# A change to a kernel

A Trainium2 kernel in raw Bass. Each change is traced through the code before it is run; then its result is given, and at the end why.

## The inputs

From the reference program:

~~~python
D_MODEL = 1024
BATCH = 1
SEQ = 512
DEPTH = 1
PLE_DIM = 256
ATTN_HEADS = 8
ATTN_HEAD_DIM = 64
ATTN_WIDTH = ATTN_HEADS * ATTN_HEAD_DIM
Q_BLOCK = 128
CONV_WIDTH = ATTN_WIDTH
CONV_K = 3
N_BRANCH = 2
PEER_HEADS = 8
PEER_NKEYS = 128
PEER_N_EXPERTS = PEER_NKEYS * PEER_NKEYS
PEER_QDIM = 256
PEER_HALF = PEER_QDIM // 2
PEER_TOPK = 16
TOKEN_CHUNK = 128
EPS = 1e-6
IN_SIZES = [ATTN_WIDTH, ATTN_WIDTH, ATTN_WIDTH, ATTN_HEADS,
            CONV_WIDTH, CONV_WIDTH, CONV_WIDTH, D_MODEL, D_MODEL]
IN_TOTAL = sum(IN_SIZES)
IN_SPLITS = np.cumsum(IN_SIZES)[:-1].tolist()
kernel_name = "fox_shortconv_peer_hybrid"
_drawn_inputs = setup_inputs
def setup_inputs(seed: int = 0) -> dict:
    key = jax.random.key(seed)
    ks = jax.random.split(key, 20)
    D = D_MODEL
    f32 = jnp.float32
    nrm = lambda k, shape, s: jax.random.normal(k, shape, f32) * s
    return {
        "x": nrm(ks[0], (BATCH, SEQ, D), 1.0),
        "p": nrm(ks[1], (DEPTH, BATCH, SEQ, PLE_DIM), 1.0),
        "g_mix": 1.0 + nrm(ks[2], (DEPTH, D), 0.02),
        "w_in": nrm(ks[3], (DEPTH, D, IN_TOTAL), D ** -0.5),
        "b_f": jax.random.uniform(ks[4], (DEPTH, ATTN_HEADS), f32, 1.0, 6.0),
        "conv_w": nrm(ks[5], (DEPTH, CONV_K, CONV_WIDTH), CONV_K ** -0.5),
        "w_branch": nrm(ks[6], (DEPTH, N_BRANCH, ATTN_WIDTH, D), ATTN_WIDTH ** -0.5),
        "w_out": nrm(ks[7], (DEPTH, D, D), D ** -0.5),
        "g_ffn": 1.0 + nrm(ks[8], (DEPTH, D), 0.02),
        "w_peer_q": nrm(ks[9], (DEPTH, D, PEER_HEADS, PEER_QDIM), D ** -0.5),
        "peer_k1": nrm(ks[10], (DEPTH, PEER_HEADS, PEER_NKEYS, PEER_HALF), PEER_HALF ** -0.5),
        "peer_k2": nrm(ks[11], (DEPTH, PEER_HEADS, PEER_NKEYS, PEER_HALF), PEER_HALF ** -0.5),
        "peer_u": nrm(ks[12], (DEPTH, PEER_N_EXPERTS, D), D ** -0.5),
        "peer_v": nrm(ks[13], (DEPTH, PEER_N_EXPERTS, D), PEER_HEADS ** -0.5),
        "g_ple": 1.0 + nrm(ks[14], (DEPTH, D), 0.02),
        "w_ple_gate": nrm(ks[15], (DEPTH, D, D), D ** -0.5),
        "w_ple_proj": nrm(ks[16], (DEPTH, PLE_DIM, D), PLE_DIM ** -0.5),
        "g_final": 1.0 + nrm(ks[17], (D,), 0.02),
    }
def setup_inputs(seed=0):
    import zlib
    import numpy as np
    out = dict(_drawn_inputs(seed))
    spreads = {}
    factors = {'g_ple': 42.925, 'g_final': 8.249}
    for name, (base, spread) in spreads.items():
        noise = np.random.default_rng([zlib.crc32(name.encode()), seed]).standard_normal(out[name].shape)
        drawn = base * np.exp(spread * noise) if base else spread * noise
        out[name] = __import__('jax').numpy.asarray(drawn.astype(out[name].dtype))
    for name, factor in factors.items():
        out[name] = (out[name] * factor).astype(out[name].dtype)
    return out
~~~

## The kernel

This version passes the check below. Parts that the changes do not touch are left out, as marked.

~~~python
from contextlib import ExitStack
import concourse.bass as bass
from concourse import mybir
F32 = mybir.dt.float32
F32R = mybir.dt.float32r
BF16 = mybir.dt.bfloat16
U32 = mybir.dt.uint32
ALU = mybir.AluOpType
ACT = mybir.ActivationFunctionType
AX = mybir.AxisListType
P = 128
T = 512
TT = T // P
D = 1024
DC = D // P
HEADS = 8
PAIRS = HEADS // 2
HD = 64
CW = 512
CC = CW // P
TAPS = 3
PH = 8
NK = 128
TOPK = 16
HK = PH * TOPK
EPS = 1e-6
MASKED = -3.0e38
UW = 1024
U_V = 0
U_MIX = U_V + 4
N_MIX = 5 * PAIRS
U_MERGE = U_MIX + N_MIX
N_MERGE = 3 * DC
U_OUT = U_MERGE + N_MERGE
U_PQ = U_OUT + DC
N_PQ = 2 * PH
U_DENSE = U_PQ + N_PQ
GB = 8
GROUPS = NK // GB
EARLY = GROUPS - 1
DENSE = T - P
IN_BUFS = 8
IN_LAG = 4
LEAD = 4
LOW_LAG = 1
POOL_U = 5
PACE = 3.95
TAIL_U = 18
LAST = 4
RING = 8
TILE_ORDER = (1, 2, 3, 0)
BATCH = 16
BATCHES = HK // BATCH
ROWS = 8
ROW_LAG = 5
U_V0 = U_DENSE + NK
U_PLE = U_DENSE + 2 * NK
U_GATE = U_PLE + 3
N_UNITS = U_GATE + DC
END_ORDER = (1, 2, 0, 3)
RAW = 4
SL = 8
MIX = ["q", "k"]
for _i in range(PAIRS):
    MIX += ["C", "x"] + (["q", "k"] if _i < PAIRS - 1 else []) + ["B"]
PAIR_CHUNKS = [36, 36, 40, 32]
AHEAD = 6
def pair_share(pair, s):
    start, n = sum(PAIR_CHUNKS[:pair]), PAIR_CHUNKS[pair]
    ahead = AHEAD if pair == 0 else 0
    def before(s):
        return start if s == 0 else start + ahead + (n - ahead) * s // (2 * TT)
    return range(before(s), before(s + 1))
GT = 32
CH = T // GT
ZERO = 1024
ZEROS = NK * DENSE // ZERO
HEAD_ORDER = [(0, 0), (0, 1), (0, 2), (0, 3), (1, 0), (0, 4), (1, 1), (0, 5), (1, 2), (0, 6)]
HEAD_ORDER += [(2, 0), (1, 3), (0, 7), (2, 1), (1, 4), (2, 2), (1, 5), (2, 3), (1, 6), (2, 4), (1, 7), (2, 5), (2, 6), (2, 7)]
def pace(i):
    return 6 + (i * 4 // 13 if i < 160 else 49 + (i - 160) * 2 // 7)
def picks_at(step):
    return [k for k in range(HK) if (k // 2 if k < BATCH else BATCH // 2 + (k - BATCH) * 7 // 8) == step]
def rows_at(step):
    return [k for k in range(HK) if BATCH // 2 + k * 7 // 8 == step]
def batch_at(step):
    return [b for b in range(BATCHES) if BATCH // 2 + 3 + BATCH * 7 // 8 * b == step]
def low_by_dve(n):
    return n >= U_DENSE + POOL_U + SL
def lows_before(n, by_dve):
    return sum(low_by_dve(k) == by_dve for k in range(n))
EXP_AT = (3, 16, 32, 48)
def peer_block_kernel(nc, xT, pT, stream, w_f, b_f, conv_w, gains, keysT, gate_dram, gelu_dram, outT):
    ctx = ExitStack()
    with ctx:
        def sb(name, shape, dt, where=ctx):
            return where.enter_context(nc.sbuf_tensor(name, shape, dt))
        score_dram = nc.dram_tensor("score_dram", (NK, P, T), F32, kind="Internal").ap()
        gates = nc.dram_tensor("gates", (P, NK, DENSE), F32, kind="Internal").ap()
        def sem(name):
            return ctx.enter_context(nc.semaphore(name))
        x = sb("x", [P, DC, T], F32)
        tokens = ExitStack()
        hh = sb("hh", [P, DC, T], F32R, tokens)
        hl = sb("hl", [P, DC, T], F32R, tokens)
# ... lines 106 to 108 left out
        wh = sb("wh", [P, SL, UW], F32R)
        wl = sb("wl", [P, SL, UW], F32R)
        ones = sb("ones", [P, P], F32)
        mean_w = sb("mean_w", [P, 1], F32)
        eps = sb("eps", [P, 1], F32)
        factor = sb("factor", [P, TT], F32)
# ... lines 115 to 117 left out
        gain = sb("gain", [P, 4, DC], F32)
# ... lines 119 to 121 left out
        sq = sb("sq", [P, 2, T], F32, mix)
        hf = sb("hf", [P, 2, T], F32, mix)
# ... lines 124 to 128 left out
        v_sb = sb("v_sb", [P, TT, CW], F32, att)
# ... lines 130 to 138 left out
        wf = sb("wf", [P, DC, HEADS], F32, att)
        wf_h = sb("wf_h", [P, DC, HEADS], F32R, att)
        wf_l = sb("wf_l", [P, DC, HEADS], F32R, att)
# ... lines 142 to 172 left out
        spare = sb("spare", [P, 2 * TT + 1], F32)
# ... lines 174 to 214 left out
        pairs = [ctx.enter_context(nc.psum_tensor(f"pair{b}", [P, D], F32)) for b in range(4)]
        psum = [pairs[b // 2][:, b % 2 * T:(b % 2 + 1) * T] for b in range(8)]
        x_in = [sem(f"x_in{i}") for i in range(4)]
        const_in = sem("const_in")
        keys_in = sem("keys_in")
        raw_in = [sem(f"raw_in{i}") for i in range(RAW)]
        hi_done = sem("hi_done")
        lo_done = sem("lo_done")
        unit_used = sem("unit_used")
        consts = sem("consts")
        consts2 = sem("consts2")
        sq_ready = sem("sq_ready")
        sq_used = sem("sq_used")
        sum_ready = sem("sum_ready")
        std_ready = sem("std_ready")
        diag_ready = sem("diag_ready")
        row_ready = sem("row_ready")
        hf_ready = sem("hf_ready")
        hh_ready = sem("hh_ready")
        h_ready = sem("h_ready")
        v_out = sem("v_out")
        f_ready = sem("f_ready")
        f_out = sem("f_out")
        f_turned = sem("f_turned")
        f_abs = sem("f_abs")
        f_exp = sem("f_exp")
        f_ln = sem("f_ln")
        logf_ready = sem("logf_ready")
        cum_ready = sem("cum_ready")
        cum_out = sem("cum_out")
        aug_in = [sem(f"aug_in{i}") for i in range(2)]
        mix_act = sem("mix_act")
        mix_dve = sem("mix_dve")
# ... lines 248 to 309 left out
        wf_split = sem("wf_split")
# ... lines 311 to 316 left out
        def by_act(m):
            return sum(k in "qkC" for k in MIX[:m])
        def by_dve(m):
            return sum(k in "xB" for k in MIX[:m])
        def wait_mix_out(eng, m):
            if MIX[m] in "qkC":
                eng.wait_ge(mix_act, by_act(m) + 1)
            else:
                eng.wait_ge(mix_dve, by_dve(m) + 1)
        def wait_low(eng, n):
            if low_by_dve(n):
                eng.wait_ge(low_own, lows_before(n + 1, True))
            else:
                eng.wait_ge(lo_done, lows_before(n + 1, False))
        @block.sync
        def _(sp):
            for i in range(4):
                sp.dma_start(x[:, 2 * i:2 * i + 2, :], xT[2 * i:2 * i + 2].rearrange("c p t -> p c t")).then_inc(x_in[i], 16)
            def load_block(b):
                if b >= IN_BUFS:
                    sp.wait_ge(w_done, b - IN_BUFS + 1)
                elif b == 0:
                    for r in range(TT - 1):
                        sp.wait_ge(scattered[r], 16 * HK)
                sp.wait_ge(score_kept[b % 4], 16 * (b // 4 + 1))
                sp.dma_start(score_in[:, b % IN_BUFS, :], score_dram[b, :, P:]).then_inc(score_back[b % IN_BUFS], 16)
                sp.dma_start(gate[:, b % IN_BUFS, :], gates[:, b, :]).then_inc(gate_in[b % IN_BUFS], 16)
            gates_flat = gates.rearrange("b a t -> b (a t)")
            def clear_gates(i):
                if i == 0:
                    sp.wait_ge(zero_set, 1)
                sp.dma_start(gates_flat[:, ZERO * i:ZERO * (i + 1)], zeros[:]).then_inc(zero_out, 16)
            for n in range(N_UNITS):
                m = n - U_V0
                for i in range(ZEROS):
                    if U_PQ + 9 + i // 2 == n:
                        clear_gates(i)
                if 0 <= m - IN_LAG < NK:
                    load_block(m - IN_LAG)
                if n >= RAW:
                    wait_low(sp, n - RAW)
                if n == U_PLE:
                    sp.dma_start(raw[:, n % RAW, :].rearrange("p (k t) -> p k t", k=2), pT).then_inc(raw_in[n % RAW], 16)
                elif U_PLE < n < U_GATE:
                    sp.dma_start(raw[:, n % RAW, :], stream[U_PLE + 5 * (n - U_PLE - 1)]).then_inc(raw_in[n % RAW], 16)
                elif n >= U_GATE:
                    half, kk = divmod(n - U_GATE, 4)
                    first = U_PLE + 5 * half + 1
                    part = stream[first:first + 4, :, 2 * P * kk:2 * P * (kk + 1)]
                    sp.dma_start(raw[:, n % RAW, :].rearrange("p (j w) -> p j w", j=4),
                                 part.rearrange("j p w -> p j w")).then_inc(raw_in[n % RAW], 16)
                else:
                    sp.dma_start(raw[:, n % RAW, :], stream[n]).then_inc(raw_in[n % RAW], 16)
            for i, tile in enumerate(END_ORDER):
                for half in range(2):
                    k = 2 * i + half
                    sp.wait_ge(out_ready, k + 1)
                    sp.dma_start(outT[4 * half:4 * (half + 1), :, tile * P:(tile + 1) * P].rearrange("c p t -> p c t"),
                                 outb[:, k % 4, :].rearrange("p (c t) -> p c t", c=4)).then_inc(stored[k % 4], 16)
            for i in range(4):
                sp.wait_ge(stored[i], 32)
        @block.gpsimd
        def _(pool):
            nc.gpsimd.memset(mean_w[:], 1.0 / D).then_inc(consts, 1)
            nc.gpsimd.memset(ones[:], 1.0).then_inc(consts, 1)
            nc.gpsimd.memset(eps[:], EPS).then_inc(consts, 1)
            nc.gpsimd.memset(ident[:], 0.0).then_inc(consts, 1)
            nc.gpsimd.memset(tri[:], 1.0).then_inc(consts, 1)
            nc.gpsimd.memset(mask[:], 0.0).then_inc(consts, 1)
            pool.wait_ge(consts, 6)
            nc.gpsimd.affine_select(out=ident[:], in_=ident[:], compare_op=ALU.not_equal, fill=1.0, base=0,
                                    pattern=[[-1, P]], channel_multiplier=1).then_inc(consts2, 1)
# ... lines 389 to 392 left out
            nc.gpsimd.iota(iota_nk[:], pattern=[[1, NK]], base=0, channel_multiplier=0,
                           allow_small_or_imprecise_dtypes=True).then_inc(consts2, 1)
            nc.gpsimd.iota(iota_k[:], pattern=[[1, TOPK]], base=0, channel_multiplier=0,
                           allow_small_or_imprecise_dtypes=True).then_inc(consts2, 1)
            nc.gpsimd.iota(token[:], pattern=[[P, TT]], base=0, channel_multiplier=1,
                           allow_small_or_imprecise_dtypes=True).then_inc(consts2, 1)
            def low(n):
                if low_by_dve(n):
                    return
                pool.wait_ge(hi_done, n + 1)
                nc.gpsimd.tensor_tensor(wl[:, n % SL, :], raw[:, n % RAW, :], wh[:, n % SL, :].bitcast(F32),
                                        ALU.subtract).then_inc(lo_done, 1)
            gate_list = gates.rearrange("b a t -> (b a t)").unsqueeze(1)
            def scatter(i):
# ... lines 407 to 413 left out
                if i == 0 or pace(i) > pace(i - 1):
                    pool.wait_ge(unit_used, U_DENSE + pace(i))
                k = TOPK * h + i % TOPK
                nc.gpsimd.indirect_dma_start(gate_list, bass.IndirectOffsetOnAxis(ap=gate_at[:, r, k:k + 1], axis=0),
                                             gate_val[:, r, k:k + 1], None).then_inc(scattered[r], 16)
            for n in range(U_PQ + SL):
                low(n)
            pool.wait_ge(unit_used, U_PQ)
            nc.gpsimd.memset(zeros[:], 0.0).then_inc(zero_set, 1)
            for n in range(U_PQ + SL, U_DENSE + SL):
# ... lines 424 to 430 left out
            def pick(k):
                nc.gpsimd.indirect_dma_start(picked[:, k:k + 1], None, score_list,
                                             bass.IndirectOffsetOnAxis(ap=score_at[:, k:k + 1], axis=0)).then_inc(picks_in[k // BATCH], 16)
            def fetch_row(k):
                if k >= ROWS:
                    pool.wait_ge(row_added, k - ROWS + 1)
                nc.gpsimd.indirect_dma_start(rows[:, k % ROWS, :], None, row_list,
                                             bass.IndirectOffsetOnAxis(ap=row_at[:, k:k + 1], axis=0)).then_inc(rows_in[k % ROWS], 16)
            pool.wait_ge(pick_ready, 2)
            pool.wait_ge(unit_used, U_V0)
            for i in range(4):
                pool.wait_ge(score_kept[i], 16 * (NK // 4))
            for step in range(NK):
                if step >= 1:
                    pool.wait_ge(unit_used, U_V0 + step)
                for k in picks_at(step):
                    pick(k)
# ... lines 448 to 450 left out
        def _(pe):
            def three(out, ah, al, bh, bl, start, stop):
                nc.tensor.matmul(out, ah, bh, start=start, stop=False)
                nc.tensor.matmul(out, ah, bl, start=False, stop=False)
                return nc.tensor.matmul(out, al, bh, start=False, stop=stop)
            def w(part, n, c):
                return part[:, n % SL, c * P:(c + 1) * P]
            def project(n, bank, c0=0, c1=DC):
                for c in range(c0, c1):
                    if c == 0:
                        wait_low(pe, n)
                    last = three(psum[bank][:], w(wh, n, c), w(wl, n, c), hh[:, c, :], hl[:, c, :], c == 0, c == DC - 1)
                if c1 == DC:
                    last.then_inc(unit_used, 1)
                return last
            def project_pair(n, bank, chunks_ready, before):
                wait_low(pe, n + 1)
                for c in range(DC):
                    pe.wait_ge(chunks_ready, before + c + 1)
                    for k in range(2):
                        last = three(psum[bank + k][:], w(wh, n + k, c), w(wl, n + k, c), hh[:, c, :], hl[:, c, :],
                                     c == 0, c == DC - 1)
                        if c == DC - 1:
                            last.then_inc(unit_used, 1)
            def norm_sums(k):
                pe.wait_ge(sq_used, DC * (k + 1))
                for tt in range(TT):
                    last = nc.tensor.matmul(psum[6][:, tt:tt + 1], rstd[:, tt * P:(tt + 1) * P], mean_w[:], start=True, stop=True)
                last.then_inc(sum_ready, 1)
                for tt in range(TT):
                    cols = slice(tt * P, (tt + 1) * P)
                    pe.wait_ge(diag_ready, TT * k + tt + 1)
                    last = nc.tensor.matmul(psum[7][:, cols], ones[:], rstd[:, cols], start=True, stop=True)
                last.then_inc(row_ready, 1)
            pe.wait_ge(consts2, 6)
            norm_sums(0)
            pe.wait_ge(wf_split, 1)
            for j in range(4):
                wait_low(pe, U_V + j)
                for c in (2 * j, 2 * j + 1):
                    pe.wait_ge(h_ready, c + 1)
                    for tt in range(TT):
                        cols = slice(tt * P, (tt + 1) * P)
                        wc = slice((c % 2) * CW, (c % 2 + 1) * CW)
                        last = three(psum[tt][:], hh[:, c, cols], hl[:, c, cols], wh[:, U_V + j, wc], wl[:, U_V + j, wc],
                                     c == 0, c == DC - 1)
                last.then_inc(unit_used, 1)
            for c in range(DC):
                last = three(psum[4][0:HEADS, :], wf_h[:, c, :], wf_l[:, c, :], hh[:, c, :], hl[:, c, :], c == 0, c == DC - 1)
            last.then_inc(f_ready, 1)
            pe.wait_ge(v_out, 1)
            project(U_MIX, 0)
            pe.wait_ge(f_out, 1)
            for tt in range(TT):
                last = nc.tensor.transpose(psum[5][:, tt * HEADS:(tt + 1) * HEADS], f_row[:, tt * P:(tt + 1) * P],
                                           ident[0:HEADS, 0:HEADS])
            last.then_inc(f_turned, 1)
            project(U_MIX + 1, 1)
            pe.wait_ge(logf_ready, 1)
            for j in range(TT):
                last = nc.tensor.matmul(psum[5][0:HEADS, j * P:T], logf[:, j, :], tri[:, 0:T - j * P],
                                        start=j == 0, stop=j == TT - 1)
            last.then_inc(cum_ready, 1)
            def rows(e):
                return slice(0, HD + 2) if e == 0 else slice(0, P)
            def transposes(g):
                e, qi = (g // TT) % 2, g % TT
                pe.wait_ge(probs_ready, g + 1)
                if g >= 1:
                    pe.wait_ge(pT_out, g)
                for kj in range(qi + 1):
                    last = nc.tensor.transpose(psum[5][:, kj * P:(kj + 1) * P], probs[g % 3][:, kj * P:(kj + 1) * P], ident[:])
                last.then_inc(pT_ready, 1)
            def values(g):
                pair, e, qi = g // (2 * TT), (g // TT) % 2, g % TT
                pe.wait_ge(pT_out, g + 1)
                if g % (2 * TT) == 0 and pair >= 2:
                    pe.wait_ge(pair_out, pair - 1)
                head = 2 * pair + e
                for kj in range(qi + 1):
                    last = nc.tensor.matmul(psum[6 + pair % 2][HD * e:HD * (e + 1), qi * P:(qi + 1) * P],
                                            v_sb[:, kj, head * HD:(head + 1) * HD], probsT[:, kj * P:(kj + 1) * P],
                                            start=kj == 0, stop=kj == qi)
                last.then_inc(pv_done, 1)
            for pair in range(PAIRS):
                for s in range(2 * TT):
# ... lines 537 to 548 left out
                    nc.tensor.matmul(psum[3 + g % 2][:, 0:(qi + 1) * P], qa[rows(e), pair % 2, e, qi * P:(qi + 1) * P],
                                     ka[rows(e), pair % 2, e, 0:(qi + 1) * P], start=True, stop=True).then_inc(logits_ready, 1)
                    if g >= 2:
                        transposes(g - 2)
# ... lines 553 to 564 left out
            for dc in range(DC):
# ... lines 566 to 574 left out
                for br, bh, bl in ((1, conv_h, conv_l), (0, attn_h, attn_l)):
                    if dc == 0 and br == 0:
                        pe.wait_ge(pair_out, PAIRS)
                    for c in range(CC):
                        last = three(psum[b + 2 + br][:], w(wh, n + 2, br * CC + c), w(wl, n + 2, br * CC + c),
                                     bh[:, c, :], bl[:, c, :], c == 0, c == CC - 1)
                last.then_inc(unit_used, 1)
            pe.wait_ge(mg_out, DC - 1)
            project_pair(U_OUT, 0, ml_ready, 0)
            for dc in range(2, DC):
                if dc >= 4:
                    pe.wait_ge(wo_out, dc - 3)
                project(U_OUT + dc, dc % 4)
            norm_sums(1)
            def score(n):
                pe.wait_ge(pq_out, n + 1)
                if n == 0:
                    pe.wait_ge(keys_in, 16)
                if n >= 2:
                    pe.wait_ge(sc_out, n - 1)
                for tt in range(TT):
                    last = nc.tensor.matmul(psum[2 + n % 2][:, tt * NK:(tt + 1) * NK], qT[:, n % 2, tt * P:(tt + 1) * P],
                                            keys[:, n, :], start=True, stop=True)
                last.then_inc(sc_ready, 1)
            pe.wait_ge(wo_out, DC)
            project_pair(U_PQ, 0, h_ready, DC)
            score(0)
# ... lines 602 to 606 left out
            def score_chunk(u, c, which):
                if c == 0 and which == 0:
                    if u < 2:
                        pe.wait_ge(pq_out, N_PQ)
                    else:
                        pe.wait_ge(early_done, u - 1)
                    wait_low(pe, U_DENSE + u)
                weights, halves = ((wh, hh), (wh, hl), (wl, hh))[which]
                last = nc.tensor.matmul(psum[u % 2][:], w(weights, U_DENSE + u, c), halves[:, c, :],
                                        start=c == 0 and which == 0, stop=c == DC - 1 and which == 2)
                if c == DC - 1 and which == 2:
                    last.then_inc(unit_used, 1)
            pe.wait_ge(sc_out, N_PQ)
            def turn_x(tile, pair):
                for c in range(DC):
                    last = nc.tensor.matmul(pairs[pair][:, c * P:(c + 1) * P], x[:, c, tile * P:(tile + 1) * P], ident[:],
                                            start=c % 4 == 0, stop=tile == 0 and c % 4 == 3)
                return last
# ... lines 625 to 634 left out
            def block_values(b, tile):
                at = slice((tile - 1) * P, tile * P)
                for half in range(2):
                    cols = slice(half * T, (half + 1) * T)
                    last = three(pairs[tile][:, cols], act_h[:, b % RING, at], act_l[:, b % RING, at],
                                 wh[:, (U_V0 + b) % SL, cols], wl[:, (U_V0 + b) % SL, cols], False, b == NK - 1)
                return last
            for b in range(NK - LAST):
                wait_low(pe, U_V0 + b)
                pe.wait_ge(wsplit, b + 1)
                for tile in range(1, TT):
# ... lines 646 to 648 left out
                    last = block_values(b, tile)
                last.then_inc(unit_used, 1)
            def turn(rows, pair, done, right=None):
                for c in range(DC):
                    if c == 4 and right is not None:
                        pe.wait_ge(right3, right)
                    last = nc.tensor.transpose(pairs[pair][:, c * P:(c + 1) * P], rows[:, c * P:(c + 1) * P], ident[:])
                    if c % 4 == 3:
                        last.then_inc(done, 1)
            def turn2(i):
                pe.wait_ge(normed2, i + 1)
                if i >= 2:
                    pe.wait_ge(hf2_ready, 2 * (i - 1))
                elif i == 0:
                    pe.wait_ge(wsplit, NK)
                turn(normed[i % 2], i % 2, turned2)
# ... lines 665 to 678 left out
            turn2(2)
            def weights(part, n, parts, k, order):
                return part[:, n % SL, :].rearrange(order, j=4, k=parts)[:, k]
            def embedding(half, tile):
                i = TT * half + tile
                if i >= 2:
                    pe.wait_ge(emb_out, i - 1)
                bank = psum[4 + i % 2].rearrange("p (j w) -> p j w", j=4)
                for k in range(2):
                    at = slice(k * T + tile * P, k * T + (tile + 1) * P)
                    n = U_PLE + 1 + half
                    last = three(bank, wh[:, U_PLE % SL, at], wl[:, U_PLE % SL, at],
                                 weights(wh, n, 2, k, "p (j k w) -> p k j w"), weights(wl, n, 2, k, "p (j k w) -> p k j w"),
                                 k == 0, k == 1)
                last.then_inc(emb_ready, 1)
# ... lines 694 to 717 left out
            def turn3(i):
                pe.wait_ge(left3, i + 1)
                if i >= 2:
                    pe.wait_ge(out_ready, 2 * (i - 1))
                turn(xt[END_ORDER[i]], i % 2, turned3, 1 if i == TT - 1 else None)
# ... lines 723 to 731 left out
        def _(act):
            for dst, src in ((gain, gains), (wf, w_f), (bfb, b_f), (convw, conv_w)):
                act.dma_start(dst[:], src).then_inc(const_in, 16)
            def high(n):
                act.wait_ge(raw_in[n % RAW], 16 * (n // RAW + 1))
                nc.scalar.activation(wh[:, n % SL, :], raw[:, n % RAW, :], ACT.Copy).then_inc(hi_done, 1)
            def next_high(n):
                if n + SL < N_UNITS:
                    act.wait_ge(unit_used, n + 1)
                    high(n + SL)
            def square(k, sqb, c):
                if c >= 2:
                    act.wait_ge(sq_used, DC * k + c - 1)
                nc.scalar.activation(sqb[:, c % 2, :], x[:, c, :], ACT.Square).then_inc(sq_ready, 1)
            def root(k):
                act.wait_ge(sum_ready, k + 1)
                nc.scalar.activation(factor[:], psum[6][:, 0:TT], ACT.Sqrt, bias=eps[:]).then_inc(std_ready, 1)
            def norm(k, hfb, highs=()):
                root(k)
                for c in range(DC):
                    act.wait_ge(hf_ready, DC * k + c + 1)
                    nc.scalar.activation(hh[:, c, :], hfb[:, c % 2, :], ACT.Copy).then_inc(hh_ready, 1)
                    for after, n in highs:
                        if after == c:
                            high(n)
            for c in range(DC):
                act.wait_ge(x_in[c // 2], 16)
                square(0, sq, c)
            high(0)
            norm(0, hf, highs=((0, 1), (2, 2), (4, 3), (6, 4)))
            for n in range(5, SL):
                high(n)
            for n in range(3):
                next_high(U_V + n)
            act.wait_ge(unit_used, U_V + 4)
            for tt in range(TT):
                last = nc.scalar.activation(v_sb[:, tt, :], psum[tt][:], ACT.Copy)
            last.then_inc(v_out, 1)
            next_high(U_V + 3)
            act.wait_ge(f_ready, 1)
            nc.scalar.activation(f_row[:], psum[4][0:HEADS, :], ACT.Copy).then_inc(f_out, 1)
            act.wait_ge(f_abs, 1)
            nc.scalar.activation(fe[:], fa[:], ACT.Exp, scale=-1.0).then_inc(f_exp, 1)
            act.wait_ge(f_exp, 1)
            nc.scalar.activation(fa[:], fe[:], ACT.Ln, bias=ones[:, 0:1]).then_inc(f_ln, 1)
            def gate_rows(pair):
                if pair == 0:
                    act.wait_ge(cum_out, 2)
                if pair >= 2:
                    act.wait_ge(logits_ready, 2 * TT * (pair - 1))
                for e, (rq, rk) in enumerate(((HD, HD + 1), (0, 1))):
                    h = 2 * pair + e
                    act.dma_start(qa[rq:rq + 1, pair % 2, e, :], cum[h:h + 1, :]).then_inc(aug_in[pair % 2], 16)
                    act.dma_start(ka[rk:rk + 1, pair % 2, e, :], ncum[h:h + 1, :]).then_inc(aug_in[pair % 2], 16)
            def mix_out(m):
                act.wait_ge(unit_used, U_MIX + m + 1)
                kind = MIX[m]
                pair = (m + 3) // 5 if kind in "qk" else (m - 2) // 5
                if kind == "C":
                    if pair >= 1:
                        act.wait_ge(mix_dve, 2 * pair - 1)
                    nc.scalar.activation(c_in, psum[m % 3][:], ACT.Copy).then_inc(mix_act, 1)
                    return
                dst = qa if kind == "q" else ka
# ... lines 796 to 810 left out
            def probs_out(g):
                act.wait_ge(pT_ready, g + 1)
                if g >= 1:
                    act.wait_ge(pv_done, g)
                qi = g % TT
                nc.scalar.activation(probsT[:, 0:(qi + 1) * P], psum[5][:, 0:(qi + 1) * P], ACT.Copy).then_inc(pT_out, 1)
            for pair in range(PAIRS):
                for s in range(2 * TT):
# ... lines 819 to 866 left out
            def score_out(n):
                act.wait_ge(sc_ready, n + 1)
                if n >= 2:
                    act.wait_ge(sc_used, n - 1)
                nc.scalar.activation(scores[:, n % 2], psum[2 + n % 2][:].rearrange("p (t n) -> p t n", t=TT),
                                     ACT.Copy).then_inc(sc_out, 1)
# ... lines 873 to 881 left out
            def scores_out(u):
                act.wait_ge(unit_used, U_DENSE + u + 1)
                if u >= 4:
                    act.wait_ge(score_kept[u % 4], 16 * (u // 4))
                nc.scalar.activation(gout[:, u % 4, :], psum[u % 2][:], ACT.Copy).then_inc(early_done, 1)
                next_high(U_DENSE + u)
                act.wait_ge(early_done, u + 1)
                act.dma_start(score_dram[u], gout[:, u % 4, :]).then_inc(score_kept[u % 4], 16)
            def act_bank(b):
                return psum[6 + b % 2 if b < LEAD else b % 2][:, 0:DENSE]
            def gelu(b):
                if b >= NK:
                    return
                act.wait_ge(score_back[b % IN_BUFS], 16 * (b // IN_BUFS + 1))
                if b == LEAD:
                    act.wait_ge(early_done, NK)
                elif 2 <= b < LEAD or b > LEAD + 1:
                    act.wait_ge(wsplit, b - 1)
                nc.scalar.activation(act_bank(b), score_in[:, b % IN_BUFS, :], ACT.Gelu).then_inc(gelu_done, 1)
            def high_act(b):
                if b >= NK:
                    return
                act.wait_ge(w_done, b + 1)
                if b >= RING:
                    act.wait_ge(unit_used, U_V0 + b - RING + 1)
                nc.scalar.activation(act_h[:, b % RING, :], act_bank(b), ACT.Copy).then_inc(wcopy, 1)
# ... lines 908 to 932 left out
            def std_of(tile):
                if tile == 0:
                    act.wait_ge(row_added, HK)
                else:
                    act.wait_ge(x_copied, tile)
                    act.wait_ge(squared2, tile)
                nc.scalar.activation(squares[:], xt[tile], ACT.Square, accum_out=ssq2[:, tile:tile + 1]).then_inc(squared2, 1)
                act.wait_ge(squared2, tile + 1)
                nc.scalar.activation(std2[:, tile:tile + 1], ssq2[:, tile:tile + 1], ACT.Sqrt, bias=eps[:],
                                     scale=1.0 / D).then_inc(std2_ready, 1)
            def high2(i):
                cols = slice(END_ORDER[i] * P, (END_ORDER[i] + 1) * P)
                for half in range(2):
                    act.wait_ge(hf2_ready, 2 * i + half + 1)
                    nc.scalar.activation(hh[:, 4 * half:4 * (half + 1), cols],
                                         hf2[:, half, :].rearrange("p (c t) -> p c t", c=4), ACT.Copy).then_inc(hh2_ready, 1)
            def embeddings(half, tiles):
                for tile in tiles:
                    i = TT * half + tile
                    act.wait_ge(emb_ready, i + 1)
                    nc.scalar.activation(emb[half][:, tile, :], psum[4 + i % 2], ACT.Copy).then_inc(emb_out, 1)
# ... lines 954 to 973 left out
            def std3_of(i):
                act.wait_ge(squared3, TT + i + 1)
                nc.scalar.activation(std3[:, i:i + 1], ssq3[:, 1, i:i + 1], ACT.Sqrt, bias=bias3[:, i:i + 1],
                                     scale=1.0 / D).then_inc(std3_ready, 1)
            for step in range(2 * TT):
                half, i = divmod(step, TT)
# ... lines 980 to 998 left out
            right = xt[END_ORDER[TT - 1]][:, T:D]
            nc.scalar.activation(right, right, ACT.Copy, scale=std3[:, TT - 1:TT]).then_inc(right3, 1)
        @block.vector
        def _(dve):
            chain = [0]
            def mark(ins):
                chain[0] += 1
                ins.then_inc(dve_own, 1)
            def link(ins):
                mark(ins)
                dve.wait_ge(dve_own, chain[0])
            def add_square(k, sqb, c):
                dve.wait_ge(sq_ready, DC * k + c + 1)
                if c == 0:
                    nc.vector.tensor_copy(rstd[:], sqb[:, 0, :]).then_inc(sq_used, 1)
                else:
                    dve.wait_ge(sq_used, DC * k + c)
                    nc.vector.tensor_tensor(rstd[:], rstd[:], sqb[:, c % 2, :], ALU.add).then_inc(sq_used, 1)
            def norm(k, hfb):
                dve.wait_ge(std_ready, k + 1)
                link(nc.vector.reciprocal(factor[:], factor[:]))
                for tt in range(TT):
                    nc.vector.tensor_scalar(rstd[:, tt * P:(tt + 1) * P], ident[:], factor[:, tt:tt + 1], None,
                                            ALU.mult).then_inc(diag_ready, 1)
                dve.wait_ge(row_ready, k + 1)
                if k == 3:
                    for c in range(DC):
                        nc.vector.scalar_tensor_tensor(out=outb[:, c, :], in0=x[:, c, :], scalar=gain[:, k, c:c + 1],
                                                       in1=psum[7][:], op0=ALU.mult, op1=ALU.mult).then_inc(out_ready, 1)
                    return
                for c in range(DC + 1):
                    if c < DC:
                        if c >= 2:
                            dve.wait_ge(h_ready, DC * k + c - 1)
                        nc.vector.scalar_tensor_tensor(out=hfb[:, c % 2, :], in0=x[:, c, :], scalar=gain[:, k, c:c + 1],
                                                       in1=psum[7][:], op0=ALU.mult, op1=ALU.mult).then_inc(hf_ready, 1)
                    if c >= 1:
                        dve.wait_ge(hf_ready, DC * k + c)
                        dve.wait_ge(hh_ready, DC * k + c)
                        nc.vector.tensor_tensor(hl[:, c - 1, :], hfb[:, (c - 1) % 2, :], hh[:, c - 1, :].bitcast(F32),
                                                ALU.subtract).then_inc(h_ready, 1)
            for c in range(DC):
                if c == 4:
                    dve.wait_ge(const_in, 64)
                    link(nc.vector.tensor_copy(wf_h[:], wf[:]))
                    nc.vector.tensor_tensor(wf_l[:], wf[:], wf_h[:].bitcast(F32), ALU.subtract).then_inc(wf_split, 1)
                add_square(0, sq, c)
            norm(0, hf)
            link(nc.vector.memset(qa[0:HD, :, 1, :], 0.0))
            link(nc.vector.memset(ka[0:HD, :, 1, :], 0.0))
            nc.vector.memset(qa[0:2, :, 1, :], 1.0)
            nc.vector.memset(ka[0:2, :, 1, :], 1.0)
            nc.vector.memset(qa[HD:HD + 2, :, 0, :], 1.0)
            nc.vector.memset(z[:, 0:TAPS - 1], 0.0)
            link(nc.vector.memset(ka[HD:HD + 2, :, 0, :], 1.0))
            nc.vector.memset(nmax[:], 0.0).then_inc(rows_ready, 1)
            dve.wait_ge(f_turned, 1)
            link(nc.vector.tensor_tensor(fz[:], psum[5][:, 0:TT * HEADS].rearrange("p (t h) -> p t h", t=TT),
                                         bfb[:].unsqueeze(1).to_broadcast([P, TT, HEADS]), ALU.add))
            link(nc.vector.tensor_scalar(fe[:], fz[:], -1.0, None, ALU.mult))
            nc.vector.tensor_tensor(fa[:], fz[:], fe[:], ALU.max).then_inc(f_abs, 1)
            link(nc.vector.tensor_scalar(fz[:], fz[:], 0.0, None, ALU.min))
            dve.wait_ge(f_ln, 1)
            nc.vector.tensor_tensor(logf[:], fz[:], fa[:], ALU.subtract).then_inc(logf_ready, 1)
            dve.wait_ge(cum_ready, 1)
            nc.vector.tensor_copy(cum[:], psum[5][0:HEADS, :]).then_inc(cum_out, 1)
            nc.vector.tensor_scalar(ncum[:], psum[5][0:HEADS, :], -1.0, None, ALU.mult).then_inc(cum_out, 1)
            def mix_out(m):
                kind, pair = MIX[m], (m - 2) // 5
                dve.wait_ge(unit_used, U_MIX + m + 1)
                if kind == "x":
                    dve.wait_ge(mix_act, by_act(m))
                    nc.vector.tensor_tensor(z[:, TAPS - 1:], psum[m % 3][:], c_in, ALU.mult).then_inc(mix_dve, 1)
                    dve.wait_ge(mix_dve, by_dve(m) + 1)
                    link(nc.vector.tensor_scalar(cv, z[:, 2:2 + T], convw[:, 2, pair:pair + 1], None, ALU.mult))
# ... lines 1074 to 1076 left out
                    return
                nc.vector.tensor_tensor(cv, psum[m % 3][:], cv, ALU.mult).then_inc(mix_dve, 1)
                dve.wait_ge(mix_dve, by_dve(m) + 1)
                link(nc.vector.tensor_copy(conv_h[:, pair, :], cv))
                link(nc.vector.tensor_tensor(conv_l[:, pair, :], cv, conv_h[:, pair, :].bitcast(F32), ALU.subtract))
            def pair_done(pair):
                dve.wait_ge(pv_done, 2 * TT * (pair + 1))
                bank = psum[6 + pair % 2]
                link(nc.vector.tensor_copy(attn_h[:, pair, :], bank[:]))
                nc.vector.tensor_tensor(attn_l[:, pair, :], bank[:], attn_h[:, pair, :].bitcast(F32),
                                        ALU.subtract).then_inc(pair_out, 1)
            for pair in range(PAIRS):
                for s in range(2 * TT):
# ... lines 1090 to 1099 left out
                    nc.vector.tensor_reduce(nmax[:, g % 3:g % 3 + 1], bank[:, 0:(qi + 1) * P], AX.X, ALU.max,
                                            negate=True).then_inc(max_ready, 1)
                    dve.wait_ge(exp_done, g + 1)
                    link(nc.vector.reciprocal(rsum[:, g % 3:g % 3 + 1], rsum[:, g % 3:g % 3 + 1]))
                    row = probs[g % 3][:, 0:(qi + 1) * P]
                    nc.vector.tensor_scalar(row, row, rsum[:, g % 3:g % 3 + 1], None, ALU.mult).then_inc(probs_ready, 1)
                    if pair >= 1 and s == 3:
                        pair_done(pair - 1)
            pair_done(PAIRS - 1)
            def split_merged(c):
                dve.wait_ge(mg_out, c + 1)
                dve.wait_ge(mh_ready, c + 1)
                nc.vector.tensor_tensor(hl[:, c, :], merged[:, c, :], hh[:, c, :].bitcast(F32), ALU.subtract).then_inc(ml_ready, 1)
            for dc in range(DC):
                b = 4 * (dc % 2)
                if dc == DC - 1:
                    for c in range(DC - 1):
                        split_merged(c)
                dve.wait_ge(unit_used, U_MERGE + 3 * dc + 3)
                dve.wait_ge(sig_done, 2 * dc + 2)
                mark(nc.vector.tensor_tensor(sig_a[:, dc % 2, :], psum[b + 2][:], sig_a[:, dc % 2, :], ALU.mult))
# ... lines 1121 to 1130 left out
            def low(n):
                dve.wait_ge(hi_done, n + 1)
                nc.vector.tensor_tensor(wl[:, n % SL, :], raw[:, n % RAW, :], wh[:, n % SL, :].bitcast(F32),
                                        ALU.subtract).then_inc(low_own, 1)
            routed = [0.0]
            low_due = [U_DENSE + POOL_U + SL]
            def beside(us):
                routed[0] += us
                if routed[0] >= PACE:
                    routed[0] -= PACE
                    low(low_due[0])
                    low_due[0] += 1
# ... lines 1143 to 1220 left out
            def act_bank(b):
                return psum[6 + b % 2 if b < LEAD else b % 2][:, 0:DENSE]
            def weigh(b):
                if b >= NK:
                    return
                dve.wait_ge(gelu_done, b + 1)
                dve.wait_ge(gate_in[b % IN_BUFS], 16 * (b // IN_BUFS + 1))
                bank = act_bank(b)
                nc.vector.tensor_tensor(bank, bank, gate[:, b % IN_BUFS, :], ALU.mult).then_inc(w_done, 1)
            def low_act(b):
                if b >= NK:
                    return
                dve.wait_ge(wcopy, b + 1)
                nc.vector.tensor_tensor(act_l[:, b % RING, :], act_bank(b), act_h[:, b % RING, :].bitcast(F32),
                                        ALU.subtract).then_inc(wsplit, 1)
            def add_row(k):
                dve.wait_ge(rows_in[k % ROWS], 16 * (k // ROWS + 1))
                if k == 0:
                    dve.wait_ge(sum_copied, 1)
                else:
                    dve.wait_ge(row_added, k)
                nc.vector.scalar_tensor_tensor(out=sparse_sum[:], in0=rows[:, k % ROWS, :], scalar=pick_w[:, k:k + 1],
                                               in1=sparse_sum[:], op0=ALU.mult, op1=ALU.add).then_inc(row_added, 1)
# ... lines 1244 to 1262 left out
            def copy_x(tile):
                if tile == TT - 1:
                    dve.wait_ge(unit_used, U_PLE)
                else:
                    dve.wait_ge(v_done, tile)
                nc.vector.tensor_copy(xt[tile], pairs[tile][:]).then_inc(x_copied, 1)
            def scale2(i):
                tile = END_ORDER[i]
                dve.wait_ge(std2_ready, tile + 1)
                link(nc.vector.reciprocal(std2[:, tile:tile + 1], std2[:, tile:tile + 1]))
                if i >= 2:
                    dve.wait_ge(turned2, 2 * (i - 1))
                nc.vector.tensor_scalar(normed[i % 2], xt[tile], std2[:, tile:tile + 1], None, ALU.mult).then_inc(normed2, 1)
            def gained(bank, k, half):
                return (bank.rearrange("p (c t) -> p c t", c=4),
                        gain[:, k, 4 * half:4 * (half + 1)].unsqueeze(2).to_broadcast([P, 4, P]))
            def gain2(i):
                for half in range(2):
                    dve.wait_ge(turned2, 2 * i + half + 1)
                    if i >= 1:
                        dve.wait_ge(hl2_ready, 2 * (i - 1) + half + 1)
                    bank, g = gained(psum[2 * (i % 2) + half], 2, half)
                    nc.vector.tensor_tensor(hf2[:, half, :].rearrange("p (c t) -> p c t", c=4), bank, g, ALU.mult).then_inc(hf2_ready, 1)
            def split2(i):
                cols = slice(END_ORDER[i] * P, (END_ORDER[i] + 1) * P)
                for half in range(2):
                    dve.wait_ge(hh2_ready, 2 * i + half + 1)
                    high = hh[:, 4 * half:4 * (half + 1), cols].bitcast(F32)
                    nc.vector.tensor_tensor(hl[:, 4 * half:4 * (half + 1), cols], hf2[:, half, :].rearrange("p (c t) -> p c t", c=4),
                                            high, ALU.subtract).then_inc(hl2_ready, 1)
# ... lines 1293 to 1313 left out
            def scale3(i):
                dve.wait_ge(std3_ready, i + 1)
                nc.vector.reciprocal(std3[:, i:i + 1], std3[:, i:i + 1]).then_inc(rstd3_ready, 1)
                dve.wait_ge(rstd3_ready, i + 1)
                part = xt[END_ORDER[i]][:, 0:T] if i == TT - 1 else xt[END_ORDER[i]]
                nc.vector.tensor_scalar(part, part, std3[:, i:i + 1], None, ALU.mult).then_inc(left3, 1)
            def out(i):
                for half in range(2):
                    k = 2 * i + half
                    dve.wait_ge(turned3, k + 1)
                    if k >= 4:
                        dve.wait_ge(stored[k % 4], 16)
                    bank, g = gained(psum[2 * (i % 2) + half], 3, half)
                    nc.vector.tensor_tensor(outb[:, k % 4, :].rearrange("p (c t) -> p c t", c=4), bank, g, ALU.mult).then_inc(out_ready, 1)
# ... lines 1328 to 1352 left out
    def tiles(w):
        k, n = w.shape
        return w.reshape(k // P, P, n // P, P).transpose(2, 1, 0, 3).reshape(n // P, P, -1)
# ... lines 1356 to 1382 left out
def kernel(**inputs):
# ... lines 1384 to 1401 left out
    args = {n: nc.dram_tensor(n, v.shape, mybir.dt.from_np(v.dtype), kind="ExternalInput").ap() for n, v in arrays.items()}
    gate_dram = nc.dram_tensor("gate_dram", (CH, P, NK, GT), F32, kind="Internal").ap()
    gelu_dram = nc.dram_tensor("gelu_dram", (GB * EARLY, P, T), F32, kind="Internal").ap()
    outT = nc.dram_tensor("outT", (DC, P, T), F32, kind="ExternalOutput").ap()
# ... lines 1406 to 1409 left out
~~~

## The check

Each version is built for the chip and then run in the instruction-level simulator with its race detector on. The run must end, and the outputs must be finite and agree with the reference within bounds. A version can fail by a data race, a semaphore race, a deadlock, NaN or inf, wrong values, a read of memory that it has not written, or a refusal by the build. The simulator fills memory that was never written with NaN and refuses most reads of bytes that still belong to an earlier tile.

## Change 1, to the kernel above

~~~diff
--- before.py
+++ after.py
@@ -232,6 +232,8 @@
         hf_ready = sem("hf_ready")
         hh_ready = sem("hh_ready")
         h_ready = sem("h_ready")
+        xh_ready = sem("xh_ready")
+        xl_ready = sem("xl_ready")
         v_out = sem("v_out")
         f_ready = sem("f_ready")
         f_out = sem("f_out")
@@ -330,7 +332,7 @@
                 eng.wait_ge(lo_done, lows_before(n + 1, False))
         @block.sync
         def _(sp):
-            for i in range(4):
+            def load_x(i):
                 sp.dma_start(x[:, 2 * i:2 * i + 2, :], xT[2 * i:2 * i + 2].rearrange("c p t -> p c t")).then_inc(x_in[i], 16)
             def load_block(b):
                 if b >= IN_BUFS:
@@ -348,6 +350,8 @@
                 sp.dma_start(gates_flat[:, ZERO * i:ZERO * (i + 1)], zeros[:]).then_inc(zero_out, 16)
             for n in range(N_UNITS):
                 m = n - U_V0
+                for i in {0: (0,), 1: (1,), 2: (2, 3)}.get(n, ()):
+                    load_x(i)
                 for i in range(ZEROS):
                     if U_PQ + 9 + i // 2 == n:
                         clear_gates(i)
@@ -477,25 +481,37 @@
                 for tt in range(TT):
                     last = nc.tensor.matmul(psum[6][:, tt:tt + 1], rstd[:, tt * P:(tt + 1) * P], mean_w[:], start=True, stop=True)
                 last.then_inc(sum_ready, 1)
+            def norm_rows(k):
                 for tt in range(TT):
                     cols = slice(tt * P, (tt + 1) * P)
                     pe.wait_ge(diag_ready, TT * k + tt + 1)
                     last = nc.tensor.matmul(psum[7][:, cols], ones[:], rstd[:, cols], start=True, stop=True)
                 last.then_inc(row_ready, 1)
+            def values(j, part, weights, first, last_part):
+                for c in (2 * j, 2 * j + 1):
+                    if part is hl:
+                        pe.wait_ge(xl_ready, c + 1)
+                    elif first:
+                        pe.wait_ge(xh_ready, c + 1)
+                    for tt in range(TT):
+                        last = nc.tensor.matmul(psum[tt][:], part[:, c, tt * P:(tt + 1) * P],
+                                                weights[:, U_V + j, (c % 2) * CW:(c % 2 + 1) * CW],
+                                                start=first and c == 0, stop=last_part and c == DC - 1)
+                return last
             pe.wait_ge(consts2, 6)
-            norm_sums(0)
+            for j in range(4):
+                pe.wait_ge(hi_done, U_V + j + 1)
+                values(j, hh, wh, True, False)
+                if j == 1:
+                    norm_sums(0)
+                values(j, hl, wh, False, False)
+                wait_low(pe, U_V + j)
+                values(j, hh, wl, False, True).then_inc(unit_used, 1)
+                if j == 1:
+                    norm_rows(0)
             pe.wait_ge(wf_split, 1)
-            for j in range(4):
-                wait_low(pe, U_V + j)
-                for c in (2 * j, 2 * j + 1):
-                    pe.wait_ge(h_ready, c + 1)
-                    for tt in range(TT):
-                        cols = slice(tt * P, (tt + 1) * P)
-                        wc = slice((c % 2) * CW, (c % 2 + 1) * CW)
-                        last = three(psum[tt][:], hh[:, c, cols], hl[:, c, cols], wh[:, U_V + j, wc], wl[:, U_V + j, wc],
-                                     c == 0, c == DC - 1)
-                last.then_inc(unit_used, 1)
             for c in range(DC):
+                pe.wait_ge(h_ready, c + 1)
                 last = three(psum[4][0:HEADS, :], wf_h[:, c, :], wf_l[:, c, :], hh[:, c, :], hl[:, c, :], c == 0, c == DC - 1)
             last.then_inc(f_ready, 1)
             pe.wait_ge(v_out, 1)
@@ -586,6 +602,7 @@
                     pe.wait_ge(wo_out, dc - 3)
                 project(U_OUT + dc, dc % 4)
             norm_sums(1)
+            norm_rows(1)
             def score(n):
                 pe.wait_ge(pq_out, n + 1)
                 if n == 0:
@@ -750,22 +767,38 @@
                 root(k)
                 for c in range(DC):
                     act.wait_ge(hf_ready, DC * k + c + 1)
+                    if k == 0:
+                        act.wait_ge(unit_used, U_V + c // 2 + 1)
                     nc.scalar.activation(hh[:, c, :], hfb[:, c % 2, :], ACT.Copy).then_inc(hh_ready, 1)
                     for after, n in highs:
                         if after == c:
                             high(n)
-            for c in range(DC):
-                act.wait_ge(x_in[c // 2], 16)
-                square(0, sq, c)
-            high(0)
-            norm(0, hf, highs=((0, 1), (2, 2), (4, 3), (6, 4)))
-            for n in range(5, SL):
-                high(n)
+            def plain_high(c):
+                nc.scalar.activation(hh[:, c, :], x[:, c, :], ACT.Copy, scale=gain[:, 0, c:c + 1]).then_inc(xh_ready, 1)
+            nc.scalar.activation(spare[:, 0:1], eps[:], ACT.Sqrt)
+            act.wait_ge(const_in, 64)
+            for i in range(2):
+                act.wait_ge(x_in[i], 16)
+                plain_high(2 * i)
+                plain_high(2 * i + 1)
+                if i == 0:
+                    high(0)
+                square(0, sq, 2 * i)
+                square(0, sq, 2 * i + 1)
+            high(1)
+            for i in range(2, 4):
+                act.wait_ge(x_in[i], 16)
+                square(0, sq, 2 * i)
+                square(0, sq, 2 * i + 1)
+            for c in range(4, DC):
+                plain_high(c)
+            high(2)
+            norm(0, hf, highs=((0, 3), (1, 4), (2, 5), (3, 6), (4, 7)))
             for n in range(3):
                 next_high(U_V + n)
             act.wait_ge(unit_used, U_V + 4)
             for tt in range(TT):
-                last = nc.scalar.activation(v_sb[:, tt, :], psum[tt][:], ACT.Copy)
+                last = nc.scalar.activation(v_sb[:, tt, :], psum[tt][:], ACT.Copy, scale=factor[:, tt:tt + 1])
             last.then_inc(v_out, 1)
             next_high(U_V + 3)
             act.wait_ge(f_ready, 1)
@@ -1037,12 +1070,21 @@
                         dve.wait_ge(hh_ready, DC * k + c)
                         nc.vector.tensor_tensor(hl[:, c - 1, :], hfb[:, (c - 1) % 2, :], hh[:, c - 1, :].bitcast(F32),
                                                 ALU.subtract).then_inc(h_ready, 1)
-            for c in range(DC):
-                if c == 4:
-                    dve.wait_ge(const_in, 64)
-                    link(nc.vector.tensor_copy(wf_h[:], wf[:]))
-                    nc.vector.tensor_tensor(wf_l[:], wf[:], wf_h[:].bitcast(F32), ALU.subtract).then_inc(wf_split, 1)
+            def plain_low(c):
+                dve.wait_ge(xh_ready, c + 1)
+                nc.vector.scalar_tensor_tensor(out=hl[:, c, :], in0=x[:, c, :], scalar=gain[:, 0, c:c + 1],
+                                               in1=hh[:, c, :].bitcast(F32), op0=ALU.mult, op1=ALU.subtract).then_inc(xl_ready, 1)
+            for i in range(2):
+                plain_low(2 * i)
+                plain_low(2 * i + 1)
+                add_square(0, sq, 2 * i)
+                add_square(0, sq, 2 * i + 1)
+            for c in range(4, DC):
                 add_square(0, sq, c)
+            for c in range(4, DC):
+                plain_low(c)
+            link(nc.vector.tensor_copy(wf_h[:], wf[:]))
+            nc.vector.tensor_tensor(wf_l[:], wf[:], wf_h[:].bitcast(F32), ALU.subtract).then_inc(wf_split, 1)
             norm(0, hf)
             link(nc.vector.memset(qa[0:HD, :, 1, :], 0.0))
             link(nc.vector.memset(ka[0:HD, :, 1, :], 0.0))
~~~

### Trace

1. The diff, hunk by hunk.
 - Two semaphores are added, `xh_ready` and `xl_ready`.
 - SP: the x loads become `load_x(i)`, issued at n=0 (chunk pair 0), n=1 (1) and n=2 (2 and 3), before the raw loads of the same n.
 - PE: `norm_sums` is split, with its second half becoming `norm_rows`. A new `values(j, part, weights, first, last_part)` works on PSUM banks 0 to 3. The V loop waits on `hi_done`, `xh_ready`, `xl_ready` and `wait_low`. `norm_sums(0)` and `norm_rows(0)` sit inside j=1. The f projection waits on `h_ready`.
 - PE: `norm_rows(1)` is placed after `norm_sums(1)`.
 - ACT: `norm` gains a `unit_used` wait for k=0. `plain_high` is new. A Sqrt from `eps` into `spare[:, 0:1]` is added, along with a `const_in` wait. The order of squares and highs changes, and the v copy gets `scale=factor`.
 - DVE: `plain_low` is added, `add_square` is reordered, the `const_in` wait is removed, and the wf split moves.

2. SP loads. The raw loads for n<4 have no wait, and x pair i still increments `x_in[i]` by 16, once each. ACT waits `x_in[0]` and `x_in[1]` in the first loop, and `x_in[2]` and `x_in[3]` in the second. Raw slot 4%4=0 is reloaded only after `wait_low(sp, 0)`. No wait is lost here.

3. Can the start of the kernel deadlock? ACT runs plain_high 0,1, high(0), square 0,1, plain_high 2,3, square 2,3, high(1), square 4 to 7, plain_high 4 to 7, high(2), root.
 - Square 2 needs `sq_used` 1. DVE runs plain_low 0,1, add_square 0,1, plain_low 2,3, add_square 2,3, add_square 4 to 7, plain_low 4 to 7. plain_low(2) needs `xh_ready` 3, and ACT issues plain_high(2) before square 2, so neither stalls the other.
 - Square 7 needs `sq_used` 6, which add_square(5) gives.
 - PE at j=1 needs `hi_done` 2, `xh_ready` 4 and `sq_used` 8. None of these depends on root.
 - root needs `sum_ready` 1, which PE gives inside j=1. `norm_rows(0)` then needs `diag_ready` 4, which DVE gives after root.
 The prologue moves forward.

4. The rest of norm(0). ACT at c=0 waits `hf_ready` 1 and `unit_used` 1, then runs high(3). c=2 waits `unit_used` 2, which comes before `norm_rows(0)`. c=4 waits 3: unit 2 needs `hi_done` 3 (high(2), already issued) and plain_low 4 and 5, issued before DVE's norm. c=6 waits 4: unit 3 needs `hi_done` 4, which high(3) gave after c=0. high(7) after c=4 needs raw slot 3 reloaded, hence low(3), which Pool runs after `hi_done` 4. The wait counts are all reachable.

5. Are `hh` and `hl` overwritten while PE still reads the plain versions? The normalised `hh[:, c]` is written after `unit_used` c//2+1, and that increment rides on the last matmul of unit c//2, which follows every hh and hl read of those chunks; the Trainium skill states that matmuls complete in program order. DVE writes `hl[:, c]` after `hh_ready` c+1, which ACT gives after that same wait. plain_low's read of `hh` is covered too, since PE waited `xl_ready` before that unit's increment. These overwrites are ordered.

6. PSUM and values. Each bank tt opens with `start` at j=0, c=0 and closes with `stop` at c=7 of the hh-by-wl part. In between, `norm_sums` uses bank 6 and `norm_rows` bank 7, so no open group's bits are cleared. The three products add up to the split product of x·gain with w. The later `scale=factor[:, tt:tt + 1]` multiplies by the reciprocal root for token tile tt on partitions. DVE's reciprocal precedes `hf_ready`, which ACT waited for. The formula is right.

7. Removed `const_in` wait on DVE. `gain`, `wf` and `bfb` are now reached through `xh_ready`: ACT waits `const_in` 64 before the first plain_high, and DVE waits `xh_ready` 1 before its first use. This closes by transitivity. PE's early `hh`/`wh` reads wait `xh_ready` and `hi_done`.

8. Later name `values(g)`: the second `def values` comes after all the new calls, so each call finds its own function. `norm_rows(1)` directly after `norm_sums(1)` restores the old second call.

9. New ACT read: `nc.scalar.activation(spare[:, 0:1], eps[:], ACT.Sqrt)`. Who writes `eps`, and what orders that write before this read? The writer is Pool: `nc.gpsimd.memset(eps[:], EPS).then_inc(consts, 1)`, the third memset of its block. On ACT the instructions ahead of the new line are the four `act.dma_start` calls for `gain`, `wf`, `bfb` and `convw`; the rest printed there are function definitions. No `act.wait_ge(consts, ...)` or `act.wait_ge(consts2, ...)` appears. The next wait, `act.wait_ge(const_in, 64)`, comes after the activation and counts ACT's own DMAs, not Pool's memsets.

10. Could the order arrive indirectly? The old read of `eps` was in `root`, behind `sum_ready`, which PE raises after `pe.wait_ge(consts2, 6)`, after Pool's wait for six memsets. That chain still protects `root`. The new activation sits before every wait on ACT, so no chain can reach it. The Trainium skill's overview says that engines run their own instruction streams in parallel and synchronize only through semaphores. Pool's write and ACT's read of `eps` are therefore unordered on every schedule. If the read ran first, it would also meet unwritten bytes. The order in time depends on four DMA issues and perhaps a table load against three small memsets; this is not decided by the code.

11. Is the result of `spare[:, 0:1]` used? Its other uses lie among left-out lines; this does not matter to the unordered read itself.

12. Weighing. The scheduling, counts, PSUM groups and arithmetic of the change close. The `eps` read in step 9 has no ordering at all, and a race detector needs no unlucky timing to see it. A read of unwritten memory is the rival form, possible only if ACT wins the race. The forecast is a data race on `eps` between Pool's memset and ACT's first activation.

Verdict before the run: it fails with a data race (chance of passing: 6 in 100).

### Result

The version failed with a data race.

~~~text
RaceCondition: Single-core race (core 0)
READ(eps) without proper synchronization with prior op WRITE(eps) which is Pool instruction #7, but this READ is only synchronized with Pool instructions through #4.
Prior Instruction I-1310 :  PL Memset out=[dt.float32@eps_set:[[1, 128], [1, 1]]] mode=Const constant=897988541  update:S[consts]++1
Current Instruction I-12484 : ACT Activation out=[dt.float32@spare_set:[[9, 128], [1, 1]]] in=[dt.float32@eps_set:[[1, 128], [1, 1]], 0, 1, 0] func=ActivationFunctionType.Sqrt 
~~~

## Trying a fix

Step 9 found this: the READ(eps) is ACT's I-12484, the Sqrt into `spare`, and the prior WRITE is I-1310, Pool instruction #7, the memset of `eps`. The READ's own ordering reaches only Pool instruction #4. ACT must wait for all six `consts` increments before its Sqrt.

~~~diff
--- before.py
+++ after.py
@@ -776,4 +776,5 @@
             def plain_high(c):
                 nc.scalar.activation(hh[:, c, :], x[:, c, :], ACT.Copy, scale=gain[:, 0, c:c + 1]).then_inc(xh_ready, 1)
+            act.wait_ge(consts, 6)
             nc.scalar.activation(spare[:, 0:1], eps[:], ACT.Sqrt)
             act.wait_ge(const_in, 64)
~~~

The wait counts the `eps` memset itself and all six increments that Pool waits for, so the read follows the write. The six printed memsets need nothing from ACT, so no cycle arises. The remaining risks are a conflict over `spare[:, 0:1]`, whose other uses are left out, and a second race in the reordered start. Neither shows in the printed lines, so a pass is likely. Chance of passing: 87 in 100.

The patched version passed the check.

The run confirms that `act.wait_ge(consts, 6)` closes the race on `eps`; the patched version was not run on a chip. The patch cures the fault and keeps the early Sqrt. It gives up that Sqrt's overlap with Pool's six memsets. "ACT must wait for all six" is stronger than the run shows: six is a count that suffices, and no run tried a lower one. The forecast leaves the other uses of `spare` open because their lines are left out.

## Why change 1 failed

The deciding rule, from the Trainium skill's overview, is that engines run in parallel and synchronize only through semaphores. Before the change, ACT first read `eps` in `root`, behind the chain of `sum_ready`, `consts2` and `consts`. The race is real on a chip. Harm to the output is another matter: the result goes to `spare[:, 0:1]`, likely only to bring in the Sqrt table early, and other uses of `spare` are left out.

The trace in hindsight. The forecast of the trace was right. Step 9 decided it, by asking who writes `eps` and listing what precedes the new read on ACT; step 10 tested the indirect chain through `sum_ready` and found the new read ahead of it. Both steps hold. Step 11 left the use of `spare` open because of left-out lines, and the result does not settle it. The patched version differs from the failing one by the one wait, so the orderings that steps 3 to 8 closed met no objection in the simulator.

To carry over. When a change adds an early read of a constant, such as an activation issued ahead of an engine's first waits, list the waits before it on that engine and check that one of them, directly or through a chain of other engines' waits, covers the write of the constant.
